# A change to a kernel

A Trainium2 kernel in raw Bass. Each change is traced through the code before it is run; then its result is given, and at the end why.

## The inputs

From the reference program:

~~~python
D_MODEL = 1024
BATCH = 1
SEQ = 256
DEPTH = 2
CHUNK = 64
Q_BLOCK = 128
HEAD_DIM = 64
A_HEADS = 4
B_HEADS = 8
C_HEADS = 8
IDX_HEADS = 4
IDX_DIM = 64
TOPK_MAX = 256
N_BRANCHES = 3
D_FF = 4 * D_MODEL
PLE_DIM = 256
ROPE_THETA = 10000.0
EPS = 1e-6
A_QK = A_HEADS * 2 * HEAD_DIM
A_V = A_HEADS * 2 * HEAD_DIM
A_WIDTH = A_V
B_WIDTH = B_HEADS * HEAD_DIM
C_WIDTH = C_HEADS * HEAD_DIM
IN_SPLITS = (A_QK, A_QK, A_V, B_WIDTH, B_WIDTH, B_WIDTH, C_WIDTH, C_WIDTH, C_WIDTH,
             IDX_HEADS * IDX_DIM, IDX_DIM, IDX_HEADS, N_BRANCHES * D_MODEL)
W_IN_COLS = (2 * A_QK + A_V + 3 * B_WIDTH + 3 * C_WIDTH + IDX_HEADS * IDX_DIM + IDX_DIM
             + IDX_HEADS + N_BRANCHES * D_MODEL)
RET_HEADS = 4
RET_DK = 128
RET_DV = 256
RET_QK = RET_HEADS * RET_DK
RET_V = RET_HEADS * RET_DV
ROPE_BASE = 10000.0
HG_HEADS = 8
HG_DK = 128
HG_DV = 128
HG_K = HG_HEADS * HG_DK
HG_V = HG_HEADS * HG_DV
HG_BLOCK = 16
SWA_HQ = 16
SWA_HKV = 4
SWA_HD = 64
SWA_WINDOW = 128
def setup_inputs(seed=0):
    out = dict(first_inputs(seed))
    for name, value in second_inputs(seed + 1).items():
        if name != "x":
            out[name + "_2"] = value
    return out
def setup_inputs(seed=0):
    import zlib
    import numpy as np
    out = dict(_drawn_inputs(seed))
    spreads = {}
    factors = {'c_q_norm': 4.73,
     'c_k_norm': 4.968,
     'ple_norm': 4.416,
     'hgrn_norm_g_2': 24.697,
     'swa_sinks_2': 31.155}
    for name, (base, spread) in spreads.items():
        noise = np.random.default_rng([zlib.crc32(name.encode()), seed]).standard_normal(out[name].shape)
        drawn = base * np.exp(spread * noise) if base else spread * noise
        out[name] = __import__('jax').numpy.asarray(drawn.astype(out[name].dtype))
    for name, factor in factors.items():
        out[name] = (out[name] * factor).astype(out[name].dtype)
    return out
~~~

## The kernel

This version passes the check below. Parts that the changes do not touch are left out, as marked.

~~~python
import math
from contextlib import ExitStack
import numpy as np
import concourse.bass as bass
from concourse import mybir
F32 = mybir.dt.float32
F32R = mybir.dt.float32r
I32 = mybir.dt.int32
ALU = mybir.AluOpType
ACT = mybir.ActivationFunctionType
AX = mybir.AxisListType.X
P = 128
S = 256
T = S // P
D = 1024
KD = D // P
HD = 64
CH = 64
NB = 512
RAW = 4
SPLIT = 3
KT = 4
TILE = KT * NB
DEPTH = 2
# ... lines 25 to 27 left out
HG_PAIR = 2 * HG_BLOCK
# ... lines 29 to 31 left out
N_EXPERTS = 8
# ... lines 33 to 76 left out
    at, n = {}, 0
    for name, a in parts.items():
        at[name] = (n, a.shape[1])
# ... lines 80 to 87 left out
def column_tiles(name, layer, rows, c0, n, role="block", block=None):
# ... lines 89 to 103 left out
            new = list(column_tiles(up, layer, KD, c, w, "up", j))
        last = late_up and j == len(blocks) - 1
# ... lines 106 to 112 left out
def block_to_turn(tiles, n):
    if n + 1 < len(tiles) and tiles[n + 1].get("before_down") and tiles[n + 1]["k"] == 0:
        return next(tile for tile in tiles if tile.get("behind_up"))
    if n + 1 < len(tiles) and tiles[n + 1].get("behind_up"):
        return None
    late = n >= 1 and tiles[n - 1]["block"] == tiles[n]["block"]
    if tiles[n]["role"] == "down" and tiles[n]["first"] and late:
        return tiles[n]
    if n + 1 < len(tiles) and tiles[n + 1]["role"] == "down" and tiles[n + 1]["first"]:
        if tiles[n + 1]["block"] != tiles[n]["block"]:
            return tiles[n + 1]
    return None
def in_two_rows(part):
    part["tiles"][0:2] = [dict(part["tiles"][0], row=k * P, rows=2, k=k, last=k == KD - 2) for k in range(0, KD, 2)]
    part["beside"] = {n + 2 if n > 1 else n: step for n, step in part["beside"].items()}
    return part
def product(use, name, of_layer, c0, n, rows=KD, **kw):
# ... lines 130 to 133 left out
def by_tokens(banks=None):
# ... lines 135 to 137 left out
def schedule():
    out = []
    ALL = [0, 1, 2, 3]
    def add(kind, **kw):
        out.append(dict(kind=kind, **kw))
# ... lines 143 to 147 left out
    for l in range(DEPTH):
# ... lines 149 to 174 left out
        products(product("merge", "w_br_c", l, 0, D, rows=4, lhs="YC", gate="G", first_branch=False, given=yc, source=True,
                         turns={1: [(merged, [0, 1], 3)]}),
                 product("resid", "w_out", l, 0, D, lhs="HT", alpha=1.0, turned=merged, source=True,
                         turns={0: [(merged, [2, 3], 3)], 3: [(x, [0, 1], 0)]}))
        xp = turned("X", "HT", gain=("ple_norm", l), banks=[0, 1, 6, 7])
        up_down = list(ffn_tiles(None, "w_up", "w_down", l, [(c, NB) for c in range(0, 4 * D, NB)], False))
        add("mlp", use="relu2", norm=True, scaled=True, tiles=up_down, alpha=1.0, source=True, turned=x, ple=l,
            turns={0: [(x, [2, 3], 2)], len(up_down) - 1: [(xp, [0, 1], 2)]})
# ... lines 183 to 190 left out
    for l in range(DEPTH):
        x = by_tokens() if l else turned("X", "HT")
        products(product("copy", "w_in_2", l, 0, 3072, lhs="HT", first=0, layer=l, turned=x,
                         turns={} if l else {0: [(x, [0, 1], 0), (x, [2, 3], 2)]},
# ... lines 195 to 217 left out
        products(product("merge", "swa_w_out_2", l, 0, D, lhs="YS", gate="GS", first_branch=False, given=ys, source=True,
                         turns={3: [(merged, [0, 1], 0)]}),
                 product("resid", "w_o_2", l, 0, D, lhs="HT", alpha=ALPHA, layer=l, turned=merged, load=2 * l + 1,
                         turns={0: [(merged, [2, 3], 3)]}, beside={2: "ln_stats"}), token_end=2 * l + 1, router_next=l % 2 == 1)
# ... lines 222 to 234 left out
def build(nc, a, out, const_at):
    stages = schedule()
    with ExitStack() as ctx:
        def sb(name, shape, dt=F32):
            return ctx.enter_context(nc.sbuf_tensor(name, [P] + shape, dt))
        def sem(name):
            return ctx.enter_context(nc.semaphore(name))
# ... lines 242 to 245 left out
        X = sb("x_residual", [T, D])
        HT = [sb(f"h_transposed_{part}", [KD, S], F32R) for part in ("high", "low")]
        YT = [sb(f"y_transposed_{part}", [KD, S], F32R) for part in ("high", "low")]
        RTR = sb("router_high_low", [KD, 2 * N_EXPERTS], F32R)
        at_projected = nc.sbuf_base
        PR = sb("projected", [T, 4992])
# ... lines 252 to 258 left out
        PT = sb("weights_transposed", [2, 384])
# ... lines 260 to 263 left out
        RSTD = sb("rsqrt", [32])
# ... lines 265 to 268 left out
        at = [0, 6 * KD, 6 * KD + DEPTH * 5 * HD, 6 * KD + DEPTH * (5 * HD + P), 6 * KD + DEPTH * (5 * HD + P + 16)]
# ... lines 270 to 291 left out
        PS = ctx.enter_context(nc.psum_tensor("banks", [P, 8, NB], F32))
# ... lines 293 to 298 left out
        buf = dict(X=X, HT=HT, PLE=PLE, YT=YT, P=PR, GB=GB, YH=YH, G=G, GS=GS, MERGED=MERGED, S0=S0, S1=S1, S2=S2)
# ... lines 300 to 304 left out
        LOGF = [y.rearrange("p k s -> p (k s)").rearrange("p (t d) -> p t d", t=T) for y in YT]
        operand = dict(HT=[x.rearrange("p k (t c) -> p k t c", t=T) for x in HT],
                       YT=[x.rearrange("p k (t c) -> p k t c", t=T) for x in YT],
# ... lines 308 to 313 left out
        SM = S2f[:, 0:768].rearrange("p (h k) -> p h k", h=2)
        KI = S2f[:, 1792:2048].rearrange("p (t d) -> p t d", t=T)
        IR = [b.rearrange("p (h k) -> p h k", h=2) for b in (S2f[:, 768:1536], S1f[:, 1024:1792])]
        IDXM = S1f[:, 1536:1920]
        IS, ISW, EQ, GT, EQT = (S2f[:, i * 384:(i + 1) * 384] for i in range(5))
        by_tile = lambda x: (x[:, 0:P], x[:, P:3 * P])
        SQ = sb("square_sums", [T])
# ... lines 321 to 326 stand in the diff
        STATE = S1f[:, 0:1024].rearrange("p (s v) -> p s v", s=8)
        HA = S1f[:, 1024:1536].rearrange("p (b t q) -> p b t q", b=2, t=T)
        QS = S1f[:, 1536:2048].rearrange("p (b q) -> p b q", b=2)
        LAMB = PR[:, 0, 1536:1536 + DEPTH * 4 * HD].rearrange("p (l i d) -> p l i d", l=DEPTH, i=4)
        HID = PRf[:, 0:2048].rearrange("p (b t c) -> p b t c", b=2, t=T)
        SG = PRf[:, 2048:4096].rearrange("p (b t c) -> p b t c", b=2, t=T)
        HIDT = [y.rearrange("p (b k) s -> p b k s", b=2) for y in YT]
# ... lines 334 to 339 left out
        XG = [[by_feature(h.rearrange("p k s -> p (k s)")[:, 0:1024]) for h in HT],
              [by_feature(QKT_R.rearrange("p a c -> p (a c)")), by_feature(YT[1].rearrange("p k s -> p (k s)")[:, 1024:2048])]]
        XROWS = [[PR_R[:, 0, 1024:2048], PR_R[:, 1, 3648:4672]], [X_R[:, t] for t in range(T)]]
        YE = [h.rearrange("p k s -> p (k s)")[:, 1024:2048].rearrange("p (b c) -> p b c", b=2) for h in HT]
# ... lines 344 to 351 left out
        low_ready = sem("weights_low_ready")
        tile_used = sem("tile_used")
        x_high = sem("transposed_high_ready")
# ... lines 355 to 403 left out
        silu_ready = sem("silu_ready")
        xsilu_ready = sem("expert_silu_ready")
        hid_high = sem("hidden_high_ready")
        hid_low = sem("hidden_low_ready")
        xh_high = sem("expert_hidden_high_ready")
        hidden_ready = sem("hidden_ready")
        hid_turned = sem("hidden_turned")
# ... lines 411 to 438 left out
        class Count:
            def __init__(self):
                self.n = {}
            def of(self, name):
                return self.n.get(name, 0)
            def add(self, name, k=1):
                self.n[name] = self.n.get(name, 0) + k
                return self.n[name]
        for n, st in enumerate(stages):
# ... lines 448 to 455 left out
        N_PAIRS = dict(A=4, C=4, W=8)
# ... lines 457 to 463 left out
        def plan_of(st):
            steps, (before, after), hold = steps_of(st), st["lead"], st.get("hold", 0)
            inner, N = steps[before + after:len(steps) - hold], N_PAIRS[st["use"]]
# ... lines 467 to 471 left out
            return next((n for n, tile in enumerate(p["tiles"]) if tile["last"] and "parts" not in p), 1)
        def second_block(p):
            return [tile for tile in p["tiles"] if tile["block"] == 1 and tile["last"]][0]
        def beside_of(p, n):
            return p.get("beside", {}).get(n, "").split(" + ") if n in p.get("beside", {}) else []
        J = D_EXP // NB
# ... lines 478 to 492 left out
        for st in stages:
# ... lines 494 to 499 left out
                for t, _, _ in turns_of(st, len(st["tiles"]) - 1):
# ... lines 501 to 509 left out
                    h += len(part["tiles"])
                for n, tile in enumerate(part["tiles"]):
# ... lines 512 to 518 left out
                    if tile["last"]:
# ... lines 520 to 538 left out
        def split_view(low, h, tile):
            if h < STATIC:
                return tile_view((WH, WL)[low], h % SPLIT, tile)
            buffer = (ring_high, ring_low)[low][(h - STATIC) % RING_SPLIT]
            return buffer[:, 0:tile["rows"] * tile["width"]].rearrange("p (k c) -> p k c", k=tile["rows"])
        def tile_view(buffer, slot, tile):
            return buffer[:, slot, 0:tile["rows"] * tile["width"]].rearrange("p (k c) -> p k c", k=tile["rows"])
        def raw_view(h, tile):
            buffer = raw[:, h % RAW] if h < STATIC else ring[(h - STATIC) % RING]
            return buffer[:, 0:tile["rows"] * tile["width"]].rearrange("p (k c) -> p k c", k=tile["rows"])
        def mlp_bank(st, tile):
            if st["use"] == "swiglu":
                return 2 * st["q"] if tile["role"] == "gate" else 2 * (1 - st["q"])
            return 2 * ((tile["block"] + st["q"]) % 2)
        def silus_before(stage):
            return sum(st["tiles"][-1]["block"] + 1 for st in stages if st["kind"] == "mlp" and st["h0"] < stage["h0"])
        static_tiles = [tile for st in stages if st["kind"] != "experts" for part in parts_of(st) for tile in part["tiles"]]
        seen = 0
        for st in stages:
# ... lines 558 to 560 left out
        block = ctx.enter_context(nc.Block())
# ... lines 562 to 578 left out
                        tile = st["tiles"][h % EXPERT]
# ... lines 580 to 595 left out
        def _(pe):
# ... lines 597 to 602 left out
                for k in range(part * tile["rows"] // parts, (part + 1) * tile["rows"] // parts):
                    begin, end = first and k == 0, last and k == tile["rows"] - 1
# ... lines 605 to 644 left out
                            tr = nc.tensor.transpose(PS[:, t["banks"][b], k * P:(k + 1) * P], X[:, b // 2, col:col + P], ident)
# ... lines 646 to 648 left out
                            tr = nc.tensor.transpose(PS[:, t["banks"][b], at:at + P],
                                                     buf[t["src"]][:, i, t["cols"][k]:t["cols"][k] + P], ident)
                    tr.then_inc(turned, 1)
                    turned_in[t["banks"][b]] = t["low"][b]
            def turn_in(st, t, banks):
                if st["kind"] == "index":
                    pe.wait_ge(qk_copied, c.of("qk"))
                elif t["source"] != "x":
                    enter(st["n"])
                turn_banks(t, banks)
# ... lines 659 to 666 left out
                tile, x = p["tiles"][n], operand[p["lhs"]]
# ... lines 668 to 675 left out
                tile_products(p["h0"] + n, tile, [PS[:, 2 * tile["pair"] + t, 0:tile["width"]] for t in range(T)],
                              lambda half, k, t: x[half][:, p.get("chunk", 0) + tile["k"] + k, t],
                              tile["k"] == 0, tile["last"], part=part, parts=parts, tokens=tokens, signal=signal)
# ... lines 679 to 691 left out
                parts = p["tiles"][n]["rows"] if at else 1
# ... lines 693 to 761 left out
            def pairs(st):
                use = st["use"]
                N = N_PAIRS[use]
# ... lines 765 to 852 left out
            def sticks(st):
# ... lines 854 to 862 left out
                for n in range(4):
# ... lines 864 to 872 left out
                    for h in range(2):
# ... lines 874 to 877 left out
                        mm = nc.tensor.matmul(PS[:, 5 + h, S:S + P], C("later"), lg[:, S:S + P], start=True, stop=True)
# ... lines 879 to 887 left out
            def retention(st):
# ... lines 889 to 899 left out
                for n in range(RET_HEADS):
# ... lines 901 to 911 left out
                    for t in range(T):
                        for kt in range(t + 1):
                            mm = nc.tensor.matmul(PS[:, 6 + n % 2, t * S:(t + 1) * S],
                                                  PT[:, n % 2, (kt + t) * P:(kt + t + 1) * P],
                                                  PR[:, kt, 1024 + n * S:1024 + (n + 1) * S], start=kt == 0, stop=kt == t)
                    mm.then_inc(ret_values, 1)
            def hgrn_scale(st):
                fill = steps_of(st)
                def sums(t):
                    if t:
                        pe.wait_ge(hg_sums_read, c.add("hg_sums"))
                    for bank, which in ((4, FROM_MIDDLE), (6, PAIR_LATER)):
                        for nb in range(2):
                            for half in range(2):
                                mm = nc.tensor.matmul(PS[:, bank + nb, :], which, LOGF[half][:, t, nb * NB:(nb + 1) * NB],
                                                      start=half == 0, stop=half == 1)
                    mm.then_inc(hg_sums, 1)
# ... lines 929 to 935 left out
                for n in range(HG_HEADS):
                    for t in range(T):
                        o = (n * T + t) * 8
                        mm = nc.tensor.matmul(PS[:, 4, o:o + 8], S0[:, t, n * P:(n + 1) * P], C("in_pair"),
                                              start=True, stop=True)
                mm.then_inc(hg_decay_full, 1)
# ... lines 942 to 944 left out
            def hgrn_heads(st):
                blocks = S // HG_PAIR
                per_tile = P // HG_PAIR
                def scores(n):
                    z = qk_turned_in()
                    c.add("hg_scores")
                    for t in range(T):
                        mm = nc.tensor.matmul(PS[:, 7, t * P:(t + 1) * P], z[:, S + t * P:S + (t + 1) * P],
                                              z[:, t * P:(t + 1) * P], start=True, stop=True)
                    mm.then_inc(hg_scores, 1)
                def keys_values(n):
# ... lines 956 to 958 left out
                    for g in range(blocks - 1):
                        t, r = g // per_tile, g % per_tile
                        rows = slice(HG_PAIR * r, HG_PAIR * (r + 1))
                        mm = nc.tensor.matmul(PS[:, 2 + r, t * P:(t + 1) * P], S2[rows, t, n * P:(n + 1) * P],
                                              PR[rows, t, 1024 + n * P:1024 + (n + 1) * P], start=True, stop=True,
                                              tile_position=(rows.start, 0))
                    mm.then_inc(kv_full, 1)
                def output(n):
# ... lines 967 to 971 left out
                    for t in range(T):
                        nc.tensor.matmul(PS[:, bank, t * P:(t + 1) * P], HA[:, n % 2, t, :],
                                         PR[:, t, 1024 + n * P:1024 + (n + 1) * P], start=t == 0, stop=True,
                                         skip_group_check=True)
                    for g in range(1, blocks):
# ... lines 977 to 979 left out
                        mm = nc.tensor.matmul(PS[HG_PAIR * r:HG_PAIR * (r + 1), bank, t * P:(t + 1) * P],
                                              QS[:, n % 2, g * HG_PAIR:(g + 1) * HG_PAIR], STATE[:, (k - 1) % 8],
                                              start=False, stop=True, tile_position=(0, HG_PAIR * r),
                                              skip_group_check=True)
                        mm.then_inc(state_used, 1)
                def start_head(n):
                    if c.of("hg_scores"):
                        pe.wait_ge(hg_masked, c.of("hg_scores"))
# ... lines 988 to 1003 left out
            def mlp(st):
                two = st["use"] == "swiglu"
                tiles = st["tiles"]
                n_blocks = tiles[-1]["block"] + 1
                def gate_by_token(n, tokens):
                    if n == 0 and tokens == [0]:
                        by_act, by_dve = st["free"][0]
                        pe.wait_ge(act_evac, by_act)
                        pe.wait_ge(dve_evac, by_dve)
                    bank, w = mlp_bank(st, tiles[n]), tiles[n]["width"]
# ... lines 1014 to 1019 stand in the diff
                    if "token_begin" in st and n < 2:
                        continue
                    j, w = tile["block"], tile["width"]
                    bank = mlp_bank(st, tile)
                    inner = turns_of(st, n)
                    for t, banks, part in inner:
# ... lines 1026 to 1032 stand in the diff
                        for i in range(turned_block["rows"]):
                            for t in range(T):
                                at = (i % 2) * S + t * P
                                tr = nc.tensor.transpose(PS[:, mlp_bank(st, dict(role="up", block=tb)) + i // 2, at:at + P],
                                                         HID[:, tb % 2, t, i * P:(i + 1) * P], ident)
                        tr.then_inc(hid_turned, 1)
                    if tile["role"] != "down":
                        if tile["k"] == 0:
# ... lines 1041 to 1048 stand in the diff
                                pe.wait_ge(dve_evac, by_dve)
                        out_of = [PS[:, bank + t, 0:w] for t in range(T)]
                        lhs = lambda part, k, t: HT[part][:, tile["k"] + k, t * P:(t + 1) * P]
                        first, last = tile["k"] == 0, tile["last"]
                    else:
                        if tile["first"]:
                            pe.wait_ge(hid_low, c.add("hid"))
                        out_of = [PS[:, 4 + 2 * t + tile["half"], :] for t in range(T)]
                        lhs = lambda part, k, t: HIDT[part][:, j % 2, k, t * P:(t + 1) * P]
                        first, last = j == 0, j == n_blocks - 1
                    if "token_end" in st and n >= len(tiles) - 2:
                        ends = ends + [(st["h0"] + n, tile, out_of, lhs, first, last)] if n == len(tiles) - 1 else [(st["h0"] + n, tile, out_of, lhs, first, last)]
                        if n == len(tiles) - 1:
# ... lines 1062 to 1067 stand in the diff
                        for t, banks, at in inner:
                            if at == part and at:
                                turn_in(st, t, banks)
                        tile_products(st["h0"] + n, tile, out_of, lhs, first, last, part=part, parts=parts)
            def route(st):
                for t in range(T):
                    turn_banks(st["turned"], [2 * t, 2 * t + 1])
# ... lines 1075 to 1078 left out
                    for k in range(KD):
                        wait_low(st["turned"]["low"][2 * t + k // 4])
                        for xp in range(2):
                            mm = nc.tensor.matmul(PS[:, t, 0:16], HT[xp][:, k, t * P:(t + 1) * P], RTR[:, k, :],
                                                  start=k == 0 and xp == 0, stop=k == KD - 1 and xp == 1)
                mm.then_inc(pe_to_dve, 1)
# ... lines 1085 to 1092 left out
            def experts(st):
                pe.drain().then_inc(choice_turned, 1)
                keep_busy(6, 2)
                def gather(q, kk, bank=5):
                    if not kk:
                        pe.wait_ge(choice_ready, q + 1)
                    elif bank == 5:
                        pe.wait_ge(gathered_read, q * 4 + kk)
                    for k in range(2):
                        f = kk * 2 + k
                        for part in range(2):
                            for t in range(T):
                                mm = nc.tensor.matmul(PS[:, bank, k * S:(k + 1) * S], XROWS[part][t][:, f * P:(f + 1) * P],
                                                      CHOICE[:, t].rearrange("p e s -> p (e s)"), start=part == 0 and t == 0,
                                                      stop=part == 1 and t == T - 1)
                    mm.then_inc(gathered, 1)
# ... lines 1109 to 1114 left out
                def spread(m, last, at, s, bank=5):
                    if bank == 5:
                        pe.wait_ge(spread_read, m * 4 + at + 1)
# ... lines 1118 to 1124 left out
                with pe.Fori(0, passes) as i:
# ... lines 1126 to 1129 left out
                    for e in range(N_EXPERTS):
                        m = i * N_EXPERTS + e
                        for n, tile in enumerate(st["tiles"]):
                            h = STATIC + e * EXPERT + n
                            j = tile["block"]
# ... lines 1135 to 1151 left out
                            turned_block = block_to_turn(st["tiles"], n)
# ... lines 1153 to 1159 left out
                            if tile["role"] != "down":
                                if tile["k"] == 0:
                                    pe.wait_ge(xh_ready, m * J + j + 1)
                                bank = par if tile["role"] == "gate" else 2 + par
# ... lines 1164 to 1183 left out
        def _(act):
# ... lines 1185 to 1223 left out
            def token_scaled(st, out_, in_, func, by=RX, scale=1.0):
                if not st.get("scaled"):
                    return nc.scalar.activation(out_, in_, func, scale=scale)
                for t in range(T):
                    i = nc.scalar.activation(out_[:, t], in_[:, t], func, scale=by[:, t:t + 1])
                return i
# ... lines 1230 to 1286 left out
                    act.wait_ge(tile_used, st["h0"])
# ... lines 1288 to 1295 left out
                tile = p["tiles"][n]
                if not tile["last"] or p["use"] not in ("copy", "gate", "raw", "ple_gate"):
# ... lines 1298 to 1300 left out
                act.wait_ge(tile_used, p["h0"] + n + 1)
# ... lines 1302 to 1338 left out
            def pairs(st):
                use = st["use"]
                N = N_PAIRS[use]
# ... lines 1342 to 1354 left out
                for n in range(N):
# ... lines 1356 to 1373 left out
                    else:
# ... lines 1375 to 1379 left out
                        nc.scalar.activation(PT.rearrange("p h k -> p (h k)"), PS[:, 6:8].rearrange("p b c -> p (b c)")[:, 0:768],
                                             ACT.Copy).then_inc(probs_act, 1)
                    for p, i in shares[n]:
                        take(p, i)
                    if use == "A":
                        act.wait_ge(values_full, c.add("values"))
                        nc.scalar.activation(PR[:, :, n * P:(n + 1) * P], PS[:, 4, 0:S].rearrange("p (t d) -> p t d", t=T),
                                             ACT.Copy).then_inc(values_read, 1)
# ... lines 1388 to 1463 left out
            def hgrn_heads(st):
                def copy_keys_values(n):
                    m = c.add("kv")
                    act.wait_ge(kv_full, m)
                    if n > 1:
                        act.wait_ge(state_ready, c.of("state") + (n - 1) * 7)
                    nc.scalar.activation(KV[:, n % 2, 0:4], PS[:, 2:6, 0:P], ACT.Copy)
                    nc.scalar.activation(KV[:, n % 2, 4:7], PS[:, 2:5, P:2 * P], ACT.Copy).then_inc(kv_copied, 1)
                def take_output(n):
                    act.wait_ge(state_used, c.of("state") + (n + 1) * 7)
                    nc.scalar.activation(YH[:, :, n * P:(n + 1) * P],
                                         PS[:, 6, 0:S].rearrange("p (t d) -> p t d", t=T),
                                         ACT.Copy).then_inc(hg_out_read, 1)
# ... lines 1477 to 1492 left out
            def mlp(st):
                two = st["use"] == "swiglu"
                if "token_begin" in st:
                    copy_turned(st["token_begin"], [0, 1])
                    split_to(st["h0"] + SPLIT)
                    copy_turned(st["token_begin"], [2, 3])
# ... lines 1499 to 1505 stand in the diff
                        act.wait_ge(hid_turned, c.add("hid"))
                        nc.scalar.activation(HIDT[0][:, tb % 2, 0:k].rearrange("p k s -> p (k s)"),
                                             PS[:, bank:bank + 2].rearrange("p b c -> p (b c)")[:, 0:k * S],
                                             ACT.Copy).then_inc(hid_high, 1)
                    split_to(h + SPLIT)
                    enter(st)
                    turns(st, n, [True])
                    if n == 0 and "load" in st:
                        load_rows(st["load"])
                    if n == 0 and "ple" in st:
                        act.dma_start(PLE, a["p"][st["ple"], 0].rearrange("(t p) d -> p t d", p=P)).then_inc(ple_in, 16)
                    norm_squares(st, n)
                    norm_wait(st, n)
                    if tile["role"] == "gate" and tile["last"]:
                        act.wait_ge(tile_used, h + 1)
                        bank = mlp_bank(st, tile)
                        nc.scalar.activation(SG[:, j % 2, :, 0:w], PS[:, bank:bank + 2, 0:w], ACT.Silu).then_inc(silu_ready, 1)
# ... lines 1523 to 1530 stand in the diff
                high_part(STATIC, st["expert_tiles"][0])
                def rows(t):
                    nc.scalar.activation(XROWS[0][t], X[:, t], ACT.Copy)
                    nc.scalar.activation(MERGED[:, t], X[:, t], ACT.Copy, scale=ALPHA).then_inc(rows_high, 1)
                copy_turned(st["turned"], [0, 1])
                rows(0)
                high_part(STATIC + 1, st["expert_tiles"][1])
                copy_turned(st["turned"], [2, 3])
                rows(1)
# ... lines 1540 to 1544 left out
            def experts(st):
                def gather(q, kk, bank=5):
                    act.wait_ge(gathered, q * 4 + kk + 1)
                    for e in range(2):
                        cp = nc.scalar.activation(XG[e][0][:, 2 * kk:2 * kk + 2],
                                                  PS[:, bank].rearrange("p (k e s) -> p e k s", k=2, e=2)[:, e], ACT.Copy)
                    cp.then_inc(gathered_high, 1)
                def copy_choice(q, half):
                    act.wait_ge(choice_turned, q + 2)
                    nc.scalar.activation(CHOICET[:, half].rearrange("p e t s -> p (e t s)"), PS[:, 5],
                                         ACT.Copy).then_inc(choice_copied, 1)
                act.wait_ge(passes_ready, 1)
                passes = act.value_load(NPASS[0:1, 0:1], min_val=1, max_val=T)
                with act.Fori(0, passes) as i:
                    for kk, bank in enumerate((5, 6, 7, 4)):
                        gather(i * PAIRS, kk, bank)
                    high_part(STATIC + 2, st["tiles"][2], (i * (PASS // RING), i * PASS))
                    for e in range(N_EXPERTS):
                        m = i * N_EXPERTS + e
                        for n, tile in enumerate(st["tiles"]):
                            h, j = e * EXPERT + n, tile["block"]
# ... lines 1566 to 1571 left out
                            turned_block = block_to_turn(st["tiles"], n)
                            if turned_block:
                                tb = turned_block["block"]
                                act.wait_ge(xh_turned, m * J + tb + 1)
                                nc.scalar.activation(HIDT2[0][:, (e * J + tb) % 2].rearrange("p k s -> p (k s)"),
                                                     PS[:, 4, :], ACT.Copy).then_inc(xh_high, 1)
                            ahead = h + RING_SPLIT - 1
                            if ahead < PASS + 2:
                                high_part(STATIC + ahead, st["tiles"][ahead % EXPERT], (i * (PASS // RING), i * PASS))
                            if tile["role"] == "gate" and tile["last"]:
                                act.wait_ge(tile_used, i * PASS + STATIC + h + 1)
                                nc.scalar.activation(SG2[:, par], PS[:, par], ACT.Silu).then_inc(xsilu_ready, 1)
                        for half in range(2):
                            act.wait_ge(tile_used, i * PASS + STATIC + (e + 1) * EXPERT - 1 + half)
                            nc.scalar.activation(YE[0][:, half], PS[:, 6 + half], ACT.Copy).then_inc(down_high, 1)
# ... lines 1587 to 1595 left out
        def _(dve):
# ... lines 1597 to 1599 left out
            def low_part(h, tile, done=0):
                dve.wait_ge(high_ready, h + 1 + done)
                v.tensor_tensor(split_view(1, h, tile), raw_view(h, tile),
                                split_view(0, h, tile).bitcast(F32), ALU.subtract).then_inc(low_ready, 1)
# ... lines 1604 to 1651 left out
            def angles():
# ... lines 1653 to 1661 left out
                for dst, turn_, shift in ((SIN, 0.0, 0.0), (COS, 0.25, math.pi / 2)):
# ... lines 1663 to 1667 left out
                    v.tensor_scalar(n1, n1, MAGIC, None, ALU.subtract)
# ... lines 1669 to 1684 left out
            def tables():
                dve.wait_ge(act_to_dve, c.add("act_to_dve"))
                for l in range(DEPTH):
                    v.tensor_tensor(LAM[:, l, 0:1], LAME[:, l, 1:2], LAME[:, l, 0:1], ALU.subtract)
                dve.drain()
                for l in range(DEPTH):
                    v.tensor_scalar(LAM[:, l, 1:2], LAM[:, l, 0:1], -(0.8 - 0.6 * math.exp(-0.3 * l)), None, ALU.add)
            def norm_scale(st, n):
                if st.get("norm") and n == 0:
                    dve.wait_ge(squares, c.add("squares"))
                    v.tensor_copy(STAT[:, 0:T], SQ[:])
                    rsqrt(T, D)
# ... lines 1697 to 1702 stand in the diff
                flat = lambda x, b: x[:, 2 * b:2 * b + 2].rearrange("p k s -> p (k s)")
                for b in banks:
                    bank = t["banks"][b]
                    dve.wait_ge(x_high, t["low"][b])
                    if "tokens" in t:
                        part = lambda x: x[:, 4 * (b % 2):4 * (b % 2) + 4, b // 2 * P:(b // 2 + 1) * P]
                        v.tensor_tensor(part(low), PS[:, bank].rearrange("p (k c) -> p k c", k=4), part(high).bitcast(F32),
                                        ALU.subtract).then_inc(x_low, 1)
                    elif t["half"]:
                        v.scalar_tensor_tensor(out=flat(low, b), in0=PS[:, bank], scalar=0.5, in1=flat(high, b).bitcast(F32),
                                               op0=ALU.mult, op1=ALU.subtract).then_inc(x_low, 1)
                    elif t["gain"] is None:
                        v.tensor_tensor(flat(low, b), PS[:, bank], flat(high, b).bitcast(F32),
                                        ALU.subtract).then_inc(x_low, 1)
                    else:
                        for k in (2 * b, 2 * b + 1):
                            i = v.scalar_tensor_tensor(out=low[:, k], in0=PS[:, bank, (k % 2) * S:(k % 2 + 1) * S],
                                                       scalar=gain_col(t["gain"], k), in1=high[:, k].bitcast(F32),
                                                       op0=ALU.mult, op1=ALU.subtract)
                        i.then_inc(x_low, 1)
            def low_given(g, n, col):
                high, low = (x[:, g["first"] + n] for x in operand[g["dst"]])
                dve.wait_ge(x_high, g["low"][n])
                v.tensor_tensor(low, PS[:, 7, col:col + S].rearrange("p (t c) -> p t c", t=T), high.bitcast(F32),
                                ALU.subtract).then_inc(x_low, 1)
# ... lines 1728 to 1732 left out
            def turns(p, n, inside):
                for t, banks, _ in turns_of(p, n, inside):
                    low_turned(t, banks)
# ... lines 1736 to 1747 left out
            def take(p, n):
                tile, use = p["tiles"][n], p["use"]
                if not tile["last"] or use in ("gate", "raw"):
# ... lines 1751 to 1759 left out
                dve.wait_ge(tile_used, p["h0"] + n + 1)
# ... lines 1761 to 1779 left out
                    v.scalar_tensor_tensor(out=X[:, :, cs], in0=X[:, :, cs], scalar=p["alpha"], in1=ps,
                                           op0=ALU.mult, op1=ALU.add).then_inc(dve_evac, 1)
                    if p.get("source"):
                        dve.drain().then_inc(source_ready, 1)
            def add_gated(p, read_by_act):
                cols = slice(p.get("first", 0), p.get("first", 0) + NB)
# ... lines 1786 to 1794 left out
            def product(st):
# ... lines 1796 to 1802 left out
                if "token_end" in st:
                    p, n = steps[-1]
                    tile = p["tiles"][n]
                    cols = slice(tile["block"] * NB, (tile["block"] + 1) * NB)
                    def add(t):
                        if t == 0:
                            dve.wait_ge(token_full, c.add("token", 2))
                        else:
                            dve.wait_ge(tile_used, p["h0"] + n + 1)
                        i = v.scalar_tensor_tensor(out=X[:, t, cols], in0=X[:, t, cols], scalar=p["alpha"],
                                                   in1=PS[:, 2 * tile["pair"] + t], op0=ALU.mult, op1=ALU.add)
                        if t == 1:
                            i.then_inc(dve_evac, 1)
                        stats(t, 1)
# ... lines 1817 to 1820 left out
            def router_parts():
                high, low = RTR[:, :, 0:N_EXPERTS], RTR[:, :, N_EXPERTS:]
# ... lines 1823 to 1886 left out
                    dve.wait_ge(act_evac, st["tiles"][0]["free"][0])
# ... lines 1888 to 1899 left out
                        dve.wait_ge(act_evac, st["tiles"][3]["evacs"][0])
# ... lines 1901 to 2025 left out
            def pairs(st):
                use = st["use"]
                N = N_PAIRS[use]
# ... lines 2029 to 2227 left out
            def centre_token(t):
# ... lines 2229 to 2232 left out
                for cols in (slice(0, NB), slice(NB, D)):
                    v.scalar_tensor_tensor(out=X[:, t, cols], in0=X[:, t, cols], scalar=RSTD[:, t:t + 1],
                                           in1=S2[:, 1, cols], op0=ALU.mult, op1=ALU.add).then_inc(source_ready, 1)
# ... lines 2236 to 2251 left out
            def layer_norm(n, low_first=None):
# ... lines 2253 to 2268 left out
                def scale(t, cols):
                    return v.scalar_tensor_tensor(out=X[:, t, cols], in0=X[:, t, cols], scalar=RSTD[:, t:t + 1],
                                                  in1=S2[:, 1, cols], op0=ALU.mult, op1=ALU.add)
                left, right = slice(0, NB), slice(NB, D)
                if final:
                    centre(slice(0, D))
                    dve.wait_ge(rsqrt_ready, len(rsqrts))
                    dve.drain()
                    for t in range(T):
                        scale(t, slice(0, D)).then_inc(out_ready, 1)
# ... lines 2279 to 2289 left out
            def mlp(st):
                two = st["use"] == "swiglu"
                if "token_begin" in st:
                    layer_norm_second(st["token_begin"], lambda: split_to(st["h0"] + SPLIT - 1))
                def add_token(t):
                    for k in range(2):
                        cols = slice(k * NB, (k + 1) * NB)
                        if t == 0:
                            dve.wait_ge(token_full, c.add("token"))
                        else:
                            dve.wait_ge(tile_used, st["h0"] + len(st["tiles"]) - 1 + k)
                        v.scalar_tensor_tensor(out=X[:, t, cols], in0=X[:, t, cols], scalar=st["alpha"],
                                               in1=PS[:, 4 + 2 * t + k], op0=ALU.mult, op1=ALU.add)
                        stats(t, k)
                def add_half(k):
# ... lines 2305 to 2312 stand in the diff
                    if n == len(st["tiles"]) - 1 and "token_end" in st:
                        layer_norm_first(st["token_end"], add_token)
                        break
                    if n == len(st["tiles"]) - 1:
                        add_half(0)
                    if n or "ln" not in st:
# ... lines 2319 to 2325 stand in the diff
                        flat = lambda x: x[:, tb % 2, 0:k].rearrange("p k s -> p (k s)")
                        dve.wait_ge(hid_high, c.add("hid"))
                        v.tensor_tensor(flat(HIDT[1]), PS[:, from_bank:from_bank + 2].rearrange("p b c -> p (b c)")[:, 0:k * S],
                                        flat(HIDT[0]).bitcast(F32), ALU.subtract).then_inc(hid_low, 1)
                    split_to(h + SPLIT)
# ... lines 2331 to 2342 stand in the diff
                    add_half(1)
            def route(st):
                L = ROUTE[:, :, 0, 0:8]
                layer_norm_second(st["token_begin"], lambda: None)
                enter(st)
                def low_rows(t):
                    dve.wait_ge(rows_high, t + 1)
                    v.tensor_tensor(XROWS[1][t], X[:, t], XROWS[0][t].bitcast(F32), ALU.subtract).then_inc(rows_low, 1)
# ... lines 2351 to 2356 left out
                for t in range(T):
                    sq = lambda x: x.rearrange("p (a b) -> p a b", a=8)
                    other = ROUTE[:, t, 0, 0:8].unsqueeze(1).broadcast_to([P, 8, 8])
                    own = ROUTE[:, t, 0, 0:8].unsqueeze(2).broadcast_to([P, 8, 8])
                    v.tensor_tensor(sq(RT[:, 0, t]), other, own, ALU.is_gt)
                    v.tensor_tensor(sq(RT[:, 1, t]), other, own, ALU.is_equal)
                dve.drain()
                for t in range(T):
                    v.tensor_tensor(RT[:, 1, t], RT[:, 1, t], C("tie_first"), ALU.mult)
                    v.tensor_scalar(ROUTE[:, t, 2, 0:8], ROUTE[:, t, 0, 0:8], MV[:, t, 0:1], None, ALU.subtract)
# ... lines 2367 to 2384 left out
            def experts(st):
# ... lines 2386 to 2388 left out
                def choose(m, q):
                    dve.wait_ge(choice_turned, q + 1)
                    for e in range(2):
                        at = (m + e) % (T * N_EXPERTS)
# ... lines 2393 to 2409 left out
                def gather(q, kk, bank=5):
                    dve.wait_ge(gathered_high, q * 4 + kk + 1)
                    for e in range(2):
                        low = v.tensor_tensor(XG[e][1][:, 2 * kk:2 * kk + 2],
                                              PS[:, bank].rearrange("p (k e s) -> p e k s", k=2, e=2)[:, e],
                                              XG[e][0][:, 2 * kk:2 * kk + 2].bitcast(F32), ALU.subtract)
                    low.then_inc(gathered_read, 1)
                def spread(m, at, s, bank=5):
                    dve.wait_ge(spread_full, m * 4 + at + 1)
                    acc = MERGED[:, s // 2, s % 2 * NB:(s % 2 + 1) * NB]
                    last = (m + T * N_EXPERTS - 1) % (T * N_EXPERTS)
# ... lines 2421 to 2425 left out
                with dve.Fori(0, passes) as i:
                    gather(i * PAIRS, 0, bank=5)
                    gather(i * PAIRS, 1, bank=6)
                    low_part(STATIC + 1, st["tiles"][1], i * PASS)
                    gather(i * PAIRS, 2, bank=7)
                    gather(i * PAIRS, 3, bank=4)
                    low_part(STATIC + 2, st["tiles"][2], i * PASS)
                    for e in range(N_EXPERTS):
                        m = i * N_EXPERTS + e
                        for n, tile in enumerate(st["tiles"]):
                            h, j = e * EXPERT + n, tile["block"]
# ... lines 2437 to 2441 left out
                            turned_block = block_to_turn(st["tiles"], n)
                            if turned_block:
                                tb = turned_block["block"]
                                flat = lambda x: x[:, (e * J + tb) % 2].rearrange("p k s -> p (k s)")
                                dve.wait_ge(xh_high, m * J + tb + 1)
                                v.tensor_tensor(flat(HIDT2[1]), PS[:, 4, :], flat(HIDT2[0]).bitcast(F32),
                                                ALU.subtract).then_inc(xh_copied, 1)
                            ahead = h + RING_SPLIT - 1
                            if ahead < PASS + 1:
                                low_part(STATIC + ahead, st["tiles"][ahead % EXPERT], i * PASS)
                            if tile["role"] == "up" and tile["last"]:
                                dve.wait_ge(xsilu_ready, m * J + j + 1)
                                dve.wait_ge(tile_used, i * PASS + STATIC + h + 1)
# ... lines 2455 to 2503 left out
~~~

## The check

Each version is built for the chip and then run in the instruction-level simulator with its race detector on. The run must end, and the outputs must be finite and agree with the reference within bounds. A version can fail by a data race, a semaphore race, a deadlock, NaN or inf, wrong values, a read of memory that it has not written, or a refusal by the build. The simulator fills memory that was never written with NaN and refuses most reads of bytes that still belong to an earlier tile.

## Change 1, to the kernel above

~~~diff
--- before.py
+++ after.py
@@ -321,6 +321,7 @@
         RX = sb("token_scale", [T])
         RXH = sb("half_token_scale", [T])
         RXQ = sb("query_token_scale", [T])
+        RX2 = sb("token_scale_squared", [T])
         ROUTE = PRf[:, 6464:6592].rearrange("p (t i e) -> p t i e", t=T, i=4)
         ROUTER = PRf[:, 6400:6464].rearrange("p (k e) -> p k e", k=KD)
         RT = PRf[:, 6144:6400].rearrange("p (i t e) -> p i t e", i=2, t=T)
@@ -1014,6 +1015,23 @@
                     tile_products(st["h0"] + n, tiles[n], [PS[:, bank + t, 0:w] for t in range(T)],
                                   lambda part, k, t: HT[part][:, tiles[n]["k"] + k, t * P:(t + 1) * P],
                                   tiles[n]["k"] == 0, tiles[n]["last"], tokens=tokens)
+                def up_products(n, inner):
+                    tile, h = tiles[n], st["h0"] + n
+                    pe.wait_ge(low_ready, h + 1)
+                    high, low = split_view(0, h, tile), split_view(1, h, tile)
+                    for k in range(tile["rows"]):
+                        for t, banks, at in inner:
+                            if at == k and at:
+                                turn_in(st, t, banks)
+                        for f in range(KT):
+                            out_ = PS[:, mlp_bank(st, tile) + f // 2, (f % 2) * S:(f % 2 + 1) * S]
+                            columns = slice(f * P, (f + 1) * P)
+                            x_high, x_low_ = (HT[i][:, tile["k"] + k] for i in range(2))
+                            begin, end = tile["k"] + k == 0 and f % 2 == 0, tile["last"] and k == tile["rows"] - 1
+                            nc.tensor.matmul(out_, high[:, k, columns], x_high, start=begin, stop=False, skip_group_check=True)
+                            nc.tensor.matmul(out_, low[:, k, columns], x_high, start=False, stop=False, skip_group_check=True)
+                            mm = nc.tensor.matmul(out_, high[:, k, columns], x_low_, start=False, stop=end, skip_group_check=True)
+                    mm.then_inc(tile_used, 1)
                 if "token_begin" in st:
                     begin_by_tokens(st["token_begin"], tiles[0:2], gate_by_token)
                 for n, tile in enumerate(tiles):
@@ -1026,7 +1044,7 @@
                         if part == 0:
                             turn_in(st, t, banks)
                     wait_operand(st, tile)
-                    turned_block = block_to_turn(tiles, n)
+                    turned_block = block_to_turn(tiles, n) if two else None
                     if turned_block:
                         tb = turned_block["block"]
                         pe.wait_ge(hidden_ready, c.add("hidden"))
@@ -1041,8 +1059,10 @@
                             if tile["role"] == "gate":
                                 if j >= 1:
                                     pe.wait_ge(silu_ready, silus_before(st) + j)
-                            elif j >= (1 if two else 2):
+                            elif two and j >= 1:
                                 pe.wait_ge(hid_low, c.of("hid") + tile.get("before_down", False))
+                            elif not two and j >= 2:
+                                pe.wait_ge(silu_ready, silus_before(st) + j - 1)
                             if j == 0 or (j == 1 and not two):
                                 by_act, by_dve = st["free"][j if not two else tile["role"] == "up"]
                                 pe.wait_ge(act_evac, by_act)
@@ -1062,6 +1082,9 @@
                             for t in range(T):
                                 for end in ends:
                                     tile_products(*end, tokens=[t], signal=t == 0)
+                        continue
+                    if not two and tile["role"] == "up":
+                        up_products(n, inner)
                         continue
                     parts = tile["rows"] if any(part for _, _, part in inner) else 1
                     for part in range(parts):
@@ -1499,7 +1522,7 @@
                 for n, tile in enumerate(st["tiles"]):
                     h, j, w = st["h0"] + n, tile["block"], tile["width"]
                     turns(st, n, [False])
-                    turned_block = block_to_turn(st["tiles"], n)
+                    turned_block = block_to_turn(st["tiles"], n) if two else None
                     if turned_block:
                         k, tb = turned_block["rows"], turned_block["block"]
                         bank = mlp_bank(st, dict(role="up", block=tb))
@@ -1523,8 +1546,19 @@
                     if not two and tile["role"] == "up" and tile["last"]:
                         act.wait_ge(tile_used, h + 1)
                         bank = mlp_bank(st, tile)
-                        token_scaled(st, SG[:, j % 2], PS[:, bank:bank + 2],
-                                     ACT.Relu).then_inc(silu_ready, 1)
+                        flat = lambda x: x[:, j % 2].rearrange("p k s -> p (k s)")
+                        nc.scalar.activation(flat(SG), PS[:, bank:bank + 2].rearrange("p b c -> p (b c)"),
+                                             ACT.Relu).then_inc(silu_ready, 1)
+                        if j >= 2:
+                            act.wait_ge(hid_low, c.of("hid") + j - 1)
+                        act.drain()
+                        nc.scalar.activation(flat(HID), flat(SG), ACT.Square)
+                        act.drain()
+                        if j >= 2:
+                            act.wait_ge(tile_used, h - 4)
+                        nc.scalar.activation(flat(HIDT[0]), flat(HID), ACT.Copy).then_inc(hid_high, 1)
+                if not two:
+                    c.add("hid", st["tiles"][-1]["block"] + 1)
                 split_to(st["h0"] + len(st["tiles"]) + SPLIT - 1)
             def route(st):
                 act.dma_start(ROUTER, a["moe_router_2"][0].rearrange("(k p) e -> p k e", p=P)).then_inc(router_in, 16)
@@ -1697,6 +1731,7 @@
                     v.tensor_copy(RX[:], RSTD[:, 0:T])
                     v.tensor_scalar(RXH[:], RSTD[:, 0:T], 0.5, None, ALU.mult)
                     v.tensor_scalar(RXQ[:], RSTD[:, 0:T], SCALE, None, ALU.mult)
+                    v.tensor_tensor(RX2[:], RSTD[:, 0:T], RSTD[:, 0:T], ALU.mult)
                     dve.drain().then_inc(scale_ready, 1)
             def low_turned(t, banks):
                 high, low = buf[t["dst"]]
@@ -2305,8 +2340,8 @@
                     cols = slice(k * NB, (k + 1) * NB)
                     dve.wait_ge(tile_used, st["h0"] + len(st["tiles"]) - 1 + k)
                     for t in range(T):
-                        v.scalar_tensor_tensor(out=X[:, t, cols], in0=X[:, t, cols], scalar=st["alpha"],
-                                               in1=PS[:, 4 + 2 * t + k], op0=ALU.mult, op1=ALU.add)
+                        v.scalar_tensor_tensor(out=X[:, t, cols], in0=PS[:, 4 + 2 * t + k], scalar=RX2[:, t:t + 1],
+                                               in1=X[:, t, cols], op0=ALU.mult, op1=ALU.add)
                     if st.get("source"):
                         dve.drain().then_inc(source_ready, 1)
                 for n, tile in enumerate(st["tiles"]):
@@ -2319,7 +2354,7 @@
                         turns(st, n, [False])
                     h, j, w = st["h0"] + n, tile["block"], tile["width"]
                     bank = mlp_bank(st, tile)
-                    turned_block = block_to_turn(st["tiles"], n)
+                    turned_block = block_to_turn(st["tiles"], n) if two else None
                     if turned_block:
                         k, tb = turned_block["rows"], turned_block["block"]
                         from_bank = mlp_bank(st, dict(role="up", block=tb))
@@ -2331,12 +2366,15 @@
                     enter(st)
                     turns(st, n, [True])
                     norm_scale(st, n)
-                    if tile["role"] == "up" and tile["last"]:
+                    if not two and tile["role"] == "up" and tile["last"]:
+                        flat = lambda x: x[:, j % 2].rearrange("p k s -> p (k s)")
+                        c.add("silu")
+                        dve.wait_ge(hid_high, c.add("hid"))
+                        v.tensor_tensor(flat(HIDT[1]), flat(HID), flat(HIDT[0]).bitcast(F32), ALU.subtract).then_inc(hid_low, 1)
+                    if two and tile["role"] == "up" and tile["last"]:
                         dve.wait_ge(silu_ready, c.add("silu"))
-                        other = SG[:, j % 2, :, 0:w]
-                        if two:
-                            dve.wait_ge(tile_used, h + 1)
-                            other = PS[:, bank:bank + 2, 0:w]
+                        dve.wait_ge(tile_used, h + 1)
+                        other = PS[:, bank:bank + 2, 0:w]
                         v.tensor_tensor(HID[:, j % 2, :, 0:w], SG[:, j % 2, :, 0:w], other, ALU.mult).then_inc(hidden_ready, 1)
                 if "token_end" not in st:
                     split_to(st["h0"] + len(st["tiles"]) + SPLIT - 1)
~~~

### Trace

1. Hunks in order.
 - SBUF: `RX2`, [P, 2] fp32, is new.
 - PE `up_products`: writes `PS[mlp_bank + f // 2]`, reads `split_view` and `HT`, increments `tile_used`.
 - PE `block_to_turn(...) if two else None`: removes the relu2 wait on `hidden_ready`, the transposes and the increment of `hid_turned`.
 - PE bank wait: relu2 `j >= 2` now waits on `silu_ready` instead of `hid_low`.
 - PE dispatch: relu2 up tiles go to `up_products` and then `continue`.
 - ACT: relu2 loses the turned-block branch. Relu into `SG`, Square into `HID` and Copy into `HIDT[0]` replace it, with `c.add("hid", blocks)` after the loop.
 - DVE `norm_scale`: writes `RX2`.
 - DVE `add_half`: PSUM times `RX2` plus X.
 - DVE turned block: swiglu only. Relu2 now subtracts from `HID` into `HIDT[1]`; the swiglu multiply remains.

2. Is the transposed up product right? Block width is 512 and `KT` is 4, so f runs 0..3. f=0 gives bank+0 columns 0:256, f=1 bank+0 columns 256:512, f=2 and f=3 the same in bank+1. The stationary operand is a [128, 128] weight slice and the moving operand is `HT[i][:, k]`, 256 tokens. The output is features by tokens. With 8 rows in two tiles of 4, `begin` holds only at row 0 for f=0 and f=2. The PSUM page says a first matmul clears the written bits of the whole bank, and a later matmul without the flag overwrites where bits are clear. f=1 has `start=False`, lands on clear bits and overwrites; after that, all four accumulate. The sum is sound.

3. Is the operand ready? `pe.wait_ge(low_ready, h + 1)` covers the high part too, since `low_part` has `dve.wait_ge(high_ready, h + 1 + done)`. `wait_operand(st, tile)` stands before the call as it did; its body is left out. At n=0 the turn `(x, [2, 3], 2)` happens at k=2, and those banks feed HT rows 4..7, used by tile 1. The local names `x_high, x_low_` shadow the semaphore only inside `up_products`; `turn_in` is a separate function. This place holds.

4. Is the up bank free? Blocks j and j-2 share a bank pair. The wait is `silu_ready >= silus_before(st) + j - 1`: j=2 needs 1, j=7 needs 6, which is block j-2's Relu each time. That Relu is now the only reader of the bank, since no transposes land there.

5. Are the ACT chain's layouts and order right? PSUM flat index is f*256+s. `flat(SG)` and `flat(HID)` are 2*512=1024 wide and `flat(HIDT[0])` is 4*256=1024 wide, so feature block f sits at k=f, as `HIDT[part][:, j % 2, k, t * P:...]` expects. Drains stand between Relu and Square and between Square and Copy. For j>=2 the reuse of HID waits on `hid_low >= base + j - 1`, that is, DVE's subtraction of block j-2.

6. Is `HIDT[0]` overwritten under the down product of block j-2? The wait `tile_used >= h - 4` looks weak, yet `act.wait_ge(tile_used, h + 1)` stands first in the same branch and covers every tile up to h. The tile order is in left-out lines, but the old bank wait on `hid_low >= c.of("hid")` for block j fits down j-2 before up j. DVE's write of `HIDT[1]` follows `hid_high`, which follows that same wait.

7. Does scaling stay equal? relu(r·x)² equals r²·relu(x)² for positive r, and r is per token, so it commutes with the down product. `add_half` has tokens on partitions and uses `RX2[:, t:t+1]`. The printed relu2 stage has `alpha=1.0`, so dropping alpha changes nothing there. The operand is one PSUM tensor and one SBUF tensor, legal on VectorE by the PSUM page. `RX2` is written before `dve.drain().then_inc(scale_ready, 1)` at n=0 and read at the last tile.

8. Now the counters, engine by engine, for the removed turned branch. The relu2 stage has 4·1024/512 = 8 blocks and is scheduled for both layers: 16 blocks in all.
 - `hidden_ready`: PE no longer does `c.add("hidden")`, and DVE no longer increments for relu2. Both stay at 0.
 - `silu_ready`: ACT increments 16 and DVE does `c.add("silu")` 16 times. Equal.
 - `hid_high`: ACT increments 16, DVE counts "hid" 16. Equal.
 - `hid_low`: DVE increments 16, PE counts "hid" 16 at the first down tiles. Equal.
 - `hid_turned`: the printed increment is `tr.then_inc(hid_turned, 1)`, inside `if turned_block`. For relu2 this never runs, so it stays at 0.

9. Who waits on `hid_turned`, and with what count? ACT: `act.wait_ge(hid_turned, c.add("hid"))`, still taken when `two`. ACT's "hid" counter is the one advanced by `c.add("hid", st["tiles"][-1]["block"] + 1)`, 8 per relu2 stage. That advance serves the `hid_low` base in layer 1 (8 + j - 1), which is right for `hid_low`, but it leaves the counter at 16 for a semaphore still at 0.

10. Follow the first swiglu mlp. PE waits on `hidden_ready >= 1`, DVE supplies it, PE transposes and raises `hid_turned` to 1. ACT waits for `hid_turned >= 17`. ACT therefore never raises `hid_high` to 17, DVE stops at `hid_high >= 17`, and PE stops at the first down tile with `hid_low >= 17`. PE cannot reach another 16 turned blocks, because each down block needs `hid_low`. All three engines stop.

11. Does a swiglu mlp run after the relu2 ones? Its schedule line is among those left out, as are some ACT lines where another `hid_turned` increment might stand. The second `for l in range(DEPTH)` loop comes after the relu2 loop, with `router_next=l % 2 == 1` sending only layer 1 to the router, and the kept `token_begin` and `gate` paths of `mlp` serve such a stage. Before the change, ACT's count and PE's increments advanced together, one per turned block, so no other source is needed to explain the passing code.

12. Weighing: the relu2 stages themselves trace clean in banks, buffers, values and counts. The one fault found is the "hid" count of ACT, shared by two semaphores of which only one still advances in relu2. It is met on every schedule at the first swiglu block, and ACT, DVE and PE should wait on each other for ever. The forecast is a deadlock.

Verdict before the run: it deadlocks (chance of passing: 5 in 100).

### Result

The version deadlocked.

~~~text
DeadlockException: Deadlock detected!
simulate(): machine quiescent with 19 timeline(s) still parked — deadlock:
  core 0 I-10298: parked on SemWait { wait: SyncWait { sync_type: semaphore, id: 164, ant_name: Some("hidden_low_ready"), wait_mode: sem_ge_imm, wait_value: Some(17), wait_reg: None }, receive_overhead_ns: 12 }
  core 0 I-21332: parked on SemWait { wait: SyncWait { sync_type: semaphore, id: 167, ant_name: Some("hidden_turned"), wait_mode: sem_ge_imm, wait_value: Some(17), wait_reg: None }, receive_overhead_ns: 8 }
  core 0 I-26659: parked on SemWait { wait: SyncWait { sync_type: semaphore, id: 163, ant_name: Some("hidden_high_ready"), wait_mode: sem_ge_imm, wait_value: Some(17), wait_reg: None }, receive_overhead_ns: 7 }
  core 0 I-30156: parked on SemWait { wait: SyncWait { sync_type: semaphore, id: 123, ant_name: Some("sums_ready"), wait_mode: sem_ge_imm, wait_value: Some(20), wait_reg: None }, receive_overhead_ns: 35 }
[cut]
~~~

## Trying a fix

Steps 9 and 10 found this fault: `hidden_turned` parks at 17 on the count 16 that ACT's `c.add("hid", ...)` left, though PE raised it in no relu2 block; the 17s on `hidden_high_ready` and `hidden_low_ready` are DVE's and PE's waits behind it.

~~~diff
--- before.py
+++ after.py
@@ -1527,5 +1527,6 @@
                         k, tb = turned_block["rows"], turned_block["block"]
                         bank = mlp_bank(st, dict(role="up", block=tb))
-                        act.wait_ge(hid_turned, c.add("hid"))
+                        c.add("hid")
+                        act.wait_ge(hid_turned, c.add("hid_turned"))
                         nc.scalar.activation(HIDT[0][:, tb % 2, 0:k].rearrange("p k s -> p (k s)"),
                                              PS[:, bank:bank + 2].rearrange("p b c -> p (b c)")[:, 0:k * S],
~~~

ACT's first swiglu block now waits for `hid_turned >= 1`, which PE's transposes supply. `hid` goes on counting all blocks, as `hid_low` does, so the relu2 base in layer 1 stays 8, and the 17s of DVE and PE are right. No wait that orders a write is weakened and no space is added. What remains is a wrong value or a race that the deadlock hid, since the outputs were never compared; steps 2 to 7 speak against it. Chance of passing: 88 in 100.

The patched version passed the check.

The run confirms that a `hidden_turned` count of its own ends the deadlock and that the outputs agree; the patched version was not run on a chip. The patch cures the fault and gives up nothing of the change. The forecast says "No wait that orders a write is weakened", but the wait before ACT's write of `HIDT[0]` falls from 17 to 1, the exact count there. No other printed place needs mending.

## Why change 1 failed

The rule comes from the code: a waited count must advance only with that semaphore's increments, so one counter cannot serve two semaphores once only one of them advances in a stage. A chip would likely hang too (not run); the Trainium skill's hang page lists unsatisfiable semaphore waits as a cause. Before the change, every block was transposed, so count and increments moved together.

The trace in hindsight. Steps 8 to 10 decided it, with the right cause. Step 11 rested on left-out schedule lines and inferred that a swiglu stage follows and that no other increment of `hid_turned` exists. The parked wait confirms the first; for the second it shows only that `hid_turned` stayed short of the count. Step 6 leaned on unprinted tile order. The patched version, which keeps the relu2 lines, is consistent with the closures in steps 2 to 7 in the simulator only.

To carry over. When a change drops one stage kind's increments of a semaphore, check every Python counter that feeds waits on it: a counter shared with another semaphore and still advanced for that stage kind, in bulk or one by one, can make a later stage's wait unreachable.
